# A change to a kernel

A Trainium2 kernel in raw Bass. Each change is traced through the code before it is run; then its result is given, and at the end why.

## The inputs

From the reference program:

~~~python
D_MODEL = 1024
BATCH = 1
SEQ = 256
DEPTH = 1
CHUNK = 64
N_MEM = 256
EPS = 1e-6
SB_HEADS = 8
SB_HEAD_DIM = 64
SB_WIDTH = SB_HEADS * SB_HEAD_DIM
SB_Q_BLOCK = 128
GDN_HEADS = 4
GDN_HEAD_DIM = 128
GDN_WIDTH = GDN_HEADS * GDN_HEAD_DIM
CONV_WIDTH = 4
X_HEADS = 4
X_HEAD_DIM = D_MODEL // X_HEADS
PEER_HEADS = 8
PEER_KEYS = 128
PEER_EXPERTS = PEER_KEYS * PEER_KEYS
PEER_TOPK = 16
PEER_QDIM = 256
PEER_TOKEN_BLOCK = 128
IN_SPLIT_SIZES = (SB_WIDTH, SB_WIDTH, SB_WIDTH, GDN_WIDTH, GDN_WIDTH, GDN_WIDTH, GDN_WIDTH,
                  GDN_HEADS, GDN_HEADS, D_MODEL, D_MODEL)
IN_COLS = 3 * SB_WIDTH + 4 * GDN_WIDTH + 2 * GDN_HEADS + 2 * D_MODEL
DEPTH_2 = 2
D_FF = 2816
NSA_HEADS = 8
NSA_KV_GROUPS = 2
HEAD_DIM = 64
NSA_WIDTH = NSA_HEADS * HEAD_DIM
KV_WIDTH = NSA_KV_GROUPS * HEAD_DIM
CMP_BLOCK = 32
CMP_STRIDE = 16
CMP_HIDDEN = 128
SLC_BLOCK = 64
RATIO = SLC_BLOCK // CMP_STRIDE
SLC_TOP_N = 16
WINDOW = 512
Q_BLOCK = 128
FORCE_BONUS = 1e4
CONV_K = 3
def setup_inputs(seed=0):
    out = dict(first_inputs(seed))
    for name, value in second_inputs(seed + 1).items():
        if name != "x":
            out[name + "_2"] = value
    return out
def setup_inputs(seed=0):
    import zlib
    import numpy as np
    out = dict(_drawn_inputs(seed))
    spreads = {}
    factors = {'g_cross': 3.41,
     'l0_cmp_pe_k_2': 8.0,
     'l1_ffn1_post_g_2': 2.889,
     'l1_w_dec1_2': 8.0,
     'l1_w_dec2_2': 8.0,
     'l1_k_k_2': 2.915,
     'l1_lnx_b_2': 5.228,
     'l1_ffn2_pre_g_2': 3.286,
     'l1_ffn2_post_g_2': 4.484}
    for name, (base, spread) in spreads.items():
        noise = np.random.default_rng([zlib.crc32(name.encode()), seed]).standard_normal(out[name].shape)
        drawn = base * np.exp(spread * noise) if base else spread * noise
        out[name] = __import__('jax').numpy.asarray(drawn.astype(out[name].dtype))
    for name, factor in factors.items():
        out[name] = (out[name] * factor).astype(out[name].dtype)
    return out
~~~

## The kernel

This version passes the check below. Parts that the changes do not touch are left out, as marked.

~~~python
from contextlib import ExitStack
import numpy as np
import concourse.bass as bass
from concourse import mybir
F32 = mybir.dt.float32
F32R = mybir.dt.float32r
U32 = mybir.dt.uint32
ACT = mybir.ActivationFunctionType
ALU = mybir.AluOpType
AX = mybir.AxisListType
P = 128
D = 1024
T = 256
KT = D // P
TB = T // P
# ... lines 16 to 19 left out
X_HEADS, X_DIM = 4, 256
# ... lines 21 to 28 left out
N_CMP = (T - CMP_BLOCK) // CMP_STRIDE + 1
CONV2_TAPS = 3
NSA_CHUNKS = 4 + 4 + 2 + 2 + 12
RW_HEADS, RW_DIM = 16, 64
# ... lines 33 to 39 left out
LEVELS = 7
# ... lines 41 to 74 left out
    tiles["level0"] = (s // 2 == t // 2) & (s < t)
# ... lines 76 to 78 left out
    for tb in range(TB):
# ... lines 80 to 88 left out
        self.bank, self.names = bank, {}
# ... lines 90 to 95 left out
        self.engine, self.semaphore, self.count = engine, semaphore, 0
# ... lines 97 to 103 left out
        sb = lambda name, slots, dtype: ctx.enter_context(nc.sbuf_tensor(name, [P, slots, CHUNK], dtype))
# ... lines 105 to 142 left out
def product(pe, out, lhs, rhs, start, stop):
# ... lines 144 to 146 left out
class Kernel:
# ... lines 148 to 157 left out
        self.ps = ctx.enter_context(nc.psum_tensor("ps", [P, 8, 512], F32))
# ... lines 159 to 161 left out
        self.xn = self.sbuf(ctx, "x_normed", KT, T)
# ... lines 163 to 165 left out
    def pair(self, ctx, name, *shape):
        return Pair(self.sbuf(ctx, f"{name}_high", *shape, dtype=F32R), self.sbuf(ctx, f"{name}_low", *shape, dtype=F32R))
    def const(self, name):
        return self.consts[:, CONST_ROWS.index(name), :]
    def column(self, name, tile):
        at, _ = COLUMN_AT[name]
# ... lines 172 to 182 left out
def over(ap, n):
    return ap.unsqueeze(1).broadcast_to([ap.shape[0], n, ap.shape[1]])
def load_constants(k, mem):
    S, stale = k.stage()
    with k.nc.Block() as block:
        @block.sync
        def _(sp):
            sp.dma_start(k.x[:, :, :], k.dram["x"]).then_inc(S["loads"], 16)
            sp.dma_start(k.columns[:, :], k.dram["columns"]).then_inc(S["loads"], 16)
            sp.dma_start(k.consts[:, 0:2, :], k.dram["consts"][:, 0:2, :]).then_inc(S["loads"], 16)
            k.w.load_ahead(sp, 0, -SPLIT)
            sp.dma_start(k.consts[:, 2:, :], k.dram["consts"][:, 2:, :]).then_inc(k.consts_loaded, 16)
            sp.dma_start(mem[:, :, :], k.dram["mem"]).then_inc(k.consts_loaded, 16)
            sp.wait_ge(S["loads"], 48)
def keep_warm(k, pe, n, bank):
    for _ in range(n):
        pe.matmul(k.ps[:, bank, 0:T], k.const("identity"), k.consts[:, 0:2, :].rearrange("p a n -> p (a n)"),
                  start=True, stop=True)
def rmsnorm(k, src, gain, dst, residual=False, parts=None):
    S, stale = k.stage()
    with ExitStack() as ctx:
        squares = k.sbuf(ctx, "squares", KT, T)
        scale, table_load = k.sbuf(ctx, "scale", 2, T), k.sbuf(ctx, "table_load", 1)
        def low_part(engine, q):
            part = slice(2 * q, 2 * q + 2)
# ... lines 208 to 210 left out
        with k.nc.Block() as block:
            @block.sync
            def _(sp):
                clear(sp, stale)
                sp.wait_ge(k.consts_loaded, 32)
            @block.scalar
            def _(act):
                act.activation(squares[:, 0:4, :], src[:, 0:4, :], ACT.Square).then_inc(S["squares_ready"], 1)
                act.activation(table_load[:, :], k.const("ones")[:, 0:1], ACT.Sqrt)
                k.w.round_high(act, k.w.taken)
                act.wait_ge(S["mean_ready"], 1)
                act.activation(scale[:, 1, :], scale[:, 0, :], ACT.Sqrt).then_inc(S["root_ready"], 1)
                if parts:
                    for q in range(4):
                        part = slice(2 * q, 2 * q + 2)
                        act.wait_ge(S["normed"], 2 * q + 2)
                        act.activation(parts.high[:, part, :], dst[:, part, :], ACT.Copy).then_inc(S["high_ready"], 1)
            @block.gpsimd
            def _(pool):
                if parts:
                    for q in (0, 1):
                        low_part(pool, q)
            @block.tensor
            def _(pe):
                pe.wait_ge(S["tiles_added"], 1)
                pe.matmul(k.ps[:, 7, 0:T], k.const("ones"), squares[:, 0, :], start=True, stop=True)\
                  .then_inc(S["sum_ready"], 1)
# ... lines 238 to 277 left out
        for tb in range(TB):
# ... lines 279 to 283 left out
        last = product(pe, k.ps[:, bank, 0:T], tiles[:, t, :], moving[:, t, :], start=t == 0, stop=t == KT - 1)
    last.then_inc(k.w.used, 1)
def project_from(k, src, dst, parts, add):
    S, stale = k.stage()
    first = k.w.taken
    with k.nc.Block() as block:
        @block.sync
        def _(sp):
            clear(sp, stale)
            k.w.load_ahead(sp, first, KT)
        @block.scalar
        def _(act):
            for part in (slice(0, 4), slice(4, 8)) if src is not None else ():
                act.activation(parts.high[:, part, :], src[:, part, :], ACT.Copy).then_inc(S["high_ready"], 1)
            for i in range(KT):
                k.w.round_high(act, first + i + 1)
        @block.tensor
        def _(pe):
            for i in range(KT):
                if i >= 4:
                    pe.wait_ge(S["tile_out"], i - 3)
                tiles = k.w.arrived(pe)
                for t in range(KT):
                    if i == 0 and t % 4 == 0 and src is not None:
                        pe.wait_ge(S["low_ready"], t // 4 + 1)
                    last = product(pe, k.ps[:, i % 4, 0:T], tiles[:, t, :], parts[:, t, :],
                                   start=t == 0, stop=t == KT - 1)
                last.then_inc(k.w.used, 1)
        @block.vector
        def _(v):
            for half, part in enumerate((slice(0, 4), slice(4, 8)) if src is not None else ()):
                v.wait_ge(S["high_ready"], half + 1)
                v.tensor_tensor(parts.low[:, part, :], src[:, part, :], parts.high[:, part, :].bitcast(F32),
                                ALU.subtract).then_inc(S["low_ready"], 1)
# ... lines 318 to 325 left out
def project_in(k, m):
    S, stale = k.stage()
# ... lines 328 to 334 left out
    with k.nc.Block() as block:
        @block.sync
        def _(sp):
            clear(sp, stale)
            sp.dma_start(m["w_ba"][:, :, :], k.dram["w_ba"]).then_inc(S["small_loaded"], 16)
            sp.dma_start(m["rows"][:, :], k.dram["gdn_rows"]).then_inc(S["small_loaded"], 16)
            k.w.load_ahead(sp, first, ALL)
        @block.tensor
        def _(pe):
            for i in range(ALL):
# ... lines 345 to 360 left out
                if i == SUMS_AFTER:
                    pe.wait_ge(S["beta_in"], 1)
                    pe.wait_ge(S["decay_in"], 1)
                    pe.wait_ge(S["values_out"], TB)
# ... lines 365 to 369 left out
        def _(v):
# ... lines 371 to 413 left out
            for i in range(ALL):
# ... lines 415 to 417 left out
                elif i == COPIED - 1:
                    for tb in range(TB):
                        v.tensor_copy(m["sb_v"][:, tb, :], k.ps[:, 4 + tb, :]).then_inc(S["values_out"], 1)
# ... lines 421 to 432 left out
        def _(act):
# ... lines 434 to 452 left out
            for group in range(3):
                part = y[:, 4 * group:4 * group + 4, :]
                act.activation(part, part, ACT.Silu).then_inc(S["silu"], 1)
# ... lines 456 to 469 left out
def stick_breaking(k, m):
    S, stale = k.stage()
    H, SEG = SB_HEADS, 3 * P
# ... lines 473 to 477 left out
        def half(h):
            return slice(64 * (h % 2), 64 * (h % 2) + 64)
        with k.nc.Block() as block:
            @block.sync
            def _(sp):
                clear(sp, stale)
# ... lines 484 to 534 left out
                own.did(v.tensor_copy(mask[:, 0:P], k.const("strict")))
                own.did(v.tensor_copy(mask[:, P:T], k.const("ones")))
                own.did(v.tensor_copy(mask[:, T:SEG], k.const("strict")))
# ... lines 538 to 557 left out
    return ap.rearrange("p h (n two b) -> p h n two b", two=2, b=1 << level)[:, :, :, int(odd), :]
def block_columns(ap, level, odd):
    return ap.rearrange("p (n two b) -> p n two b", two=2, b=1 << level)[:, :, int(odd), :]
HALVES = (slice(0, 64), slice(64, 128))
# ... lines 562 to 576 stand in the diff
            pe.wait_ge(S["inverse_started"], min(i + 3, groups))
        else:
            pe.wait_ge(S["inverse_updated"], i - groups + 1)
        if i >= 2:
            pe.wait_ge(S["product_masked"], i - 1)
        for h in range(size):
            out = k.ps[:, 3 * (i % 2), 64 * h:64 * h + 64]
            if level < LEVELS - 1:
                for part in HALVES:
                    last = pe.matmul(out[part, :], lt[:, g, h, part], x[:, g, h, part], start=True, stop=True)
            else:
                last = pe.matmul(out[64:128, :], lt[:, g, h, 64:128], x[:, g, h, 0:64], start=True, stop=True)
        last.then_inc(S["product_ready"], 1)
    product_step(0)
    for i in range(n):
# ... lines 592 to 595 left out
        if i >= 2:
            pe.wait_ge(S["inverse_updated"], i - 1)
# ... lines 598 to 611 left out
def invert_scalar(k, act, S, x, groups):
    size = x.shape[2]
    for g in range(groups):
        act.wait_ge(S["level0_transposed"], g + 1)
        act.activation(x[:, g, :, :], k.ps[:, 3 * (g % 2), 0:P * size].rearrange("p (h n) -> p h n", n=P),
                       ACT.Copy).then_inc(S["inverse_started"], 1)
def clear_updates(k, v, own, size):
    for bank in (1, 4):
        own.did(v.memset(k.ps[:, bank:bank + 2, 0:64 * size], 0.0))
    own.settle()
def level0(k, v, own, S, lt, u, g):
    size = u.shape[2]
    own.did(v.scalar_tensor_tensor(u[:, g, :, :], lt[:, g, :, :], -1.0, over(k.const("level0"), size),
# ... lines 625 to 631 stand in the diff
        v.wait_ge(S["product_ready"], i + 1)
        if i >= 2:
            v.wait_ge(S["updates_ready"], i - 1)
        src = k.ps[:, 3 * (i % 2), 0:64 * size].rearrange("p (h n) -> p h n", n=64)
        if level < LEVELS - 1:
            ins = v.tensor_tensor(pc[:, i % 2, :, :], src, over(inner_mask(k, level), size), ALU.mult)
        else:
            ins = v.tensor_copy(pc[64:128, i % 2, :, :], src[64:128, :, :])
        ins.then_inc(S["product_masked"], 1)
    mask_product(0)
    for i in range(n):
        g, level = i % groups, 1 + i // groups
        if i + 1 < n:
            mask_product(i + 1)
        v.wait_ge(S["updates_ready"], i + 1)
        if level < LEVELS - 1:
# ... lines 648 to 657 stand in the diff
def gdn_chunks(k, m):
    S, stale = k.stage()
    H = GDN_HEADS
    q, kk, vv = (lambda h: m["qkv"][:, h, :]), (lambda h: m["qkv"][:, 4 + h, :]), (lambda h: m["qkv"][:, 8 + h, :])
    with ExitStack() as ctx:
        sb = lambda name, *shape: k.sbuf(ctx, name, *shape)
# ... lines 664 to 668 left out
        lt, qk_t = sb("lt", 2, H, P), sb("qk_t", 2, H, P)
        x, pc = sb("inverse", 4, 2, P), sb("product", 2, 2, 64)
# ... lines 671 to 675 left out
        q_dec, state = sb("q_dec", H, P), sb("state", H, P)
        with k.nc.Block() as block:
            @block.sync
            def _(sp):
                clear(sp, stale)
            @block.tensor
            def _(pe):
                for tb in range(TB):
                    tok = slice(P * tb, P * tb + P)
# ... lines 685 to 687 left out
                    for h in range(H):
# ... lines 689 to 691 left out
                        pe.matmul(k.ps[:, 2, cols], kk(h)[:, tok], kk(h)[:, tok], start=True, stop=True)
                        pe.matmul(k.ps[:, 3, cols], kk(h)[:, tok], q(h)[:, tok], start=True, stop=True)
                    pe.matmul(k.ps[:, 4, 0:H], k.const("upto"), m["decay"][:, 1, tb, :],
                              start=True, stop=True).then_inc(S["scores_ready"], 1)
                for tb in range(TB):
                    tok = slice(P * tb, P * tb + P)
                    if tb:
                        pe.wait_ge(S["tokens_out"], tb)
                    for h in range(H):
                        cols = slice(P * h, P * h + P)
                        pe.transpose(k.ps[:, 6, cols], kk(h)[:, tok], k.const("identity"))
                        last = pe.transpose(k.ps[:, 7, cols], vv(h)[:, tok], k.const("identity"))
# ... lines 704 to 709 stand in the diff
                for h in range(H):
                    cols = slice(P * h, P * h + P)
                    pe.matmul(k.ps[:, 0, cols], inverse_t[:, 0, h, :], v_beta[:, 0, h, :], start=True, stop=True)
                    pe.matmul(k.ps[:, 1, cols], inverse_t[:, 1, h, :], v_beta[:, 1, h, :], start=True, stop=True)
                    last = pe.matmul(k.ps[:, 2, cols], k_beta[:, 1, h, :], inverse_t[:, 1, h, :], start=True, stop=True)
                last.then_inc(S["solved"], 1)
# ... lines 716 to 730 left out
                last.then_inc(S["outputs_ready"], 1)
            @block.scalar
            def _(act):
# ... lines 734 to 741 left out
                act.wait_ge(S["solved"], 1)
                act.activation(uu[:, 0, :, :], four(k.ps[:, 0, :]), ACT.Copy)
                act.activation(uu[:, 1, :, :], four(k.ps[:, 1, :]), ACT.Copy)
                act.activation(w_t[:, :, :], four(k.ps[:, 2, :]), ACT.Copy).then_inc(S["solution_out"], 1)
                act.wait_ge(S["state_ready"], 1)
                act.activation(state[:, :, :], four(k.ps[:, 4, :]), ACT.Copy).then_inc(S["state_out"], 1)
                act.activation(m["o_gdn"][:, :, 0:P], four(k.ps[:, 3, :]), ACT.Copy)
                act.wait_ge(S["outputs_ready"], 1)
# ... lines 750 to 774 left out
                    own.did(v.tensor_tensor(qk_t[:, tb, :, :], qk_t[:, tb, :, :], over(k.const("upto"), H), ALU.mult))
                    own.settle()
                    v.tensor_tensor(lt[:, tb, :, :], lt[:, tb, :, :], over(k.const("strict"), H), ALU.mult)\
# ... lines 778 to 800 left out
    S, stale = k.stage()
# ... lines 802 to 806 left out
            def _(sp):
                clear(sp, stale)
            @block.scalar
            def _(act):
                act.activation(sq[:, :, :], o[:, :, :], ACT.Square).then_inc(S["squares"], 1)
                act.wait_ge(S["means"], 4)
                act.activation(sq[:, :, :], sq[:, :, :], ACT.Sqrt).then_inc(S["roots"], 1)
            @block.tensor
            def _(pe):
                pe.wait_ge(S["squares"], 1)
                for i in range(4):
                    pe.matmul(k.ps[:, i, 0:T], k.const("ones"), sq[:, i, :], start=True, stop=True)\
                      .then_inc(S["sums"], 1)
# ... lines 820 to 833 left out
def merge_branches(k, m, merged):
    S, stale = k.stage()
    first = k.w.taken
    with ExitStack() as ctx:
        part = k.sbuf(ctx, "gated", 2, T)
        with k.nc.Block() as block:
            @block.sync
            def _(sp):
                clear(sp, stale)
                k.w.load_ahead(sp, first, KT)
# ... lines 844 to 879 left out
            def _(act):
                for b, src in enumerate((m["o_sb"], m["o_gdn"])):
                    act.activation(m["parts"].high[:, 4 * b:4 * b + 4, :], src[:, :, :], ACT.Copy)\
                       .then_inc(S["high_ready"], 1)
                for i in range(KT):
                    k.w.round_high(act, first + i + 1)
                    act.wait_ge(S["tile_merged"], i + 1)
                    act.activation(merged.high[:, i, :], k.xn[:, i, :], ACT.Copy).then_inc(S["merged_high"], 1)
def token_mixer(k):
    with ExitStack() as ctx:
        sb = lambda name, *shape: k.sbuf(ctx, name, *shape)
# ... lines 891 to 894 left out
        with ExitStack() as early:
            eb = lambda name, *shape: k.sbuf(early, name, *shape)
# ... lines 897 to 905 left out
        project_from(k, None, k.x, merged, add=True)
def cross_attention(k, mem):
    with ExitStack() as ctx:
        q, kk = k.sbuf(ctx, "xq", KT, T), k.sbuf(ctx, "xk", KT, T)
        v_tok = k.sbuf(ctx, "xv", TB, D)
# ... lines 911 to 915 left out
        project_from(k, None, k.x, parts, add=True)
def cross_project(k, q, kk, v_tok, parts, mem_parts):
    S, stale = k.stage()
# ... lines 919 to 921 left out
        def _(sp):
            clear(sp, stale)
            k.w.load_ahead(sp, first, 3 * KT)
        @block.tensor
        def _(pe):
            for i in range(2 * KT):
                if i >= 4:
                    pe.wait_ge(S["copied"], i - 3)
                feature_tiles(k, pe, i % 4, parts if i < KT else mem_parts, k.w.arrived(pe))
            for i in range(KT):
                token_chunk(k, pe, mem_parts, i, 4 * P)
        @block.scalar
        def _(act):
            for i in range(3 * KT):
                k.w.round_high(act, first + i + 1)
        @block.vector
        def _(v):
            for i in range(3 * KT):
                v.wait_ge(k.w.used, first + i + 1)
                if i < 2 * KT:
                    out = q[:, i, :] if i < KT else kk[:, i - KT, :]
                    v.tensor_copy(out, k.ps[:, i % 4, 0:T]).then_inc(S["copied"], 1)
                elif i % 4 == 3:
                    n = (i - 2 * KT) // 4
                    for tb in range(TB):
                        v.tensor_copy(v_tok[:, tb, 512 * n:512 * n + 512], k.ps[:, 4 + 2 * n + tb, :])
                k.w.split_low(v, first + i + 1)
def cross_heads(k, q, kk, v_tok, parts):
    S, stale = k.stage()
    N = X_HEADS * TB
    with ExitStack() as ctx:
# ... lines 953 to 955 left out
        with k.nc.Block() as block:
            @block.sync
            def _(sp):
                clear(sp, stale)
            @block.tensor
            def _(pe):
                for i in range(N):
                    h, tb = i // TB, i % TB
                    if i >= 4:
                        pe.wait_ge(S["scores_out"], i - 3)
# ... lines 966 to 978 left out
                for h in range(X_HEADS):
                    pe.wait_ge(S["transposed_out"], TB * (h + 1))
                    for c in range(2):
# ... lines 982 to 987 left out
                        last.then_inc(S["outputs_ready"], 1)
            @block.vector
            def _(v):
# ... lines 991 to 997 left out
                for i in range(N):
                    v.wait_ge(S["scores_out"], i + 1)
# ... lines 1000 to 1014 left out
            def _(act):
                for i in range(N):
                    act.wait_ge(S["max_ready"], i + 1)
                    act.activation(p[:, i, :], k.ps[:, i % 4, 0:T], ACT.Exp, bias=top[:, i:i + 1],
                                   scale=X_DIM ** -0.5, accum_out=total[:, i:i + 1])\
                       .then_inc(S["scores_out"], 1)
                for n in range(KT):
                    act.wait_ge(S["outputs_ready"], n + 1)
                    act.activation(parts.high[:, n, :], k.ps[:, 6 + n % 2, 0:T], ACT.Copy)\
                       .then_inc(S["high_ready"], 1)
def peer(k):
    with ExitStack() as ctx:
        sb = lambda name, *shape, dtype=F32: k.sbuf(ctx, name, *shape, dtype=dtype)
# ... lines 1028 to 1044 left out
class Route:
    def __init__(self, k, ctx):
        H, K = PEER_HEADS, TOPK
        sb = lambda name, *shape, dtype=F32: k.sbuf(ctx, name, *shape, dtype=dtype)
# ... lines 1049 to 1060 left out
def peer_experts(k, ctx, parts):
    S, stale = k.stage()
    first = k.w.taken
    N, K = 2 * PEER_HEADS, TOPK
# ... lines 1065 to 1067 left out
    sb = lambda name, *shape, dtype=F32: k.sbuf(ctx, name, *shape, dtype=dtype)
# ... lines 1069 to 1078 left out
    with k.nc.Block() as block:
        @block.sync
        def _(sp):
            clear(sp, stale)
            sp.dma_start(keys[:, :, :], k.dram["subkeys"]).then_inc(S["keys_loaded"], 16)
            k.w.load_ahead(sp, first, N)
# ... lines 1085 to 1197 left out
        def _(v):
# ... lines 1199 to 1243 left out
            def add_features(tb):
                for half in range(2):
                    v.wait_ge(S["features_ready"], 2 * tb + half + 1)
                    part = k.x[:, 4 * half:4 * half + 4, P * tb:P * tb + P]
# ... lines 1248 to 1274 left out
def ffn(k, name):
    S, stale = k.stage()
# ... lines 1277 to 1279 left out
    with ExitStack() as ctx:
        sb = lambda name, *shape: k.sbuf(ctx, name, *shape)
        x_parts, h_parts = k.pair(ctx, "moving", KT, T), k.pair(ctx, "hidden", 2, T)
        gate, up, hidden = sb("gate", 2, T), sb("up", 2, T), sb("hidden_full", 2, T)
        squares, y, scale = sb("squares", KT, T), sb("ffn_out", KT, T), sb("inverse_rms", 3, T)
# ... lines 1285 to 1291 left out
        with k.nc.Block() as block:
            @block.sync
            def _(sp):
                clear(sp, stale)
                k.w.load_ahead(sp, first, 3 * FT)
# ... lines 1297 to 1336 left out
            def _(act):
                for half in range(2):
                    part = slice(4 * half, 4 * half + 4)
# ... lines 1340 to 1402 left out
            def _(pool):
                pool.wait_ge(S["inverse_ready"], 2)
                add_output(pool, Steps(pool, S["pool_steps"]), slice(6, 8))
def nsa_mixer(k):
    with ExitStack() as ctx:
        sb = lambda name, *shape: k.sbuf(ctx, name, *shape)
# ... lines 1409 to 1419 left out
def nsa_project(k, m):
    S, stale = k.stage()
# ... lines 1422 to 1424 left out
    with k.nc.Block() as block:
        @block.sync
        def _(sp):
            clear(sp, stale)
            sp.dma_start(m["w_g"][:, :, :], k.dram["w_g"]).then_inc(S["small_loaded"], 16)
            sp.dma_start(m["pos"][:, :, :], k.dram["cmp_pos"]).then_inc(S["cmp_loaded"], 16)
            sp.dma_start(m["w1"][:, :, :, :], k.dram["cmp_w1"]).then_inc(S["cmp_loaded"], 16)
            sp.dma_start(m["w2"][:, :, :], k.dram["cmp_w2"]).then_inc(S["cmp_loaded"], 16)
            k.w.load_ahead(sp, first, NSA_CHUNKS)
            sp.wait_ge(S["cmp_loaded"], 48)
# ... lines 1435 to 1451 left out
        def _(act):
            for i in range(NSA_CHUNKS):
                k.w.round_high(act, first + i + 1)
                if i == GATES_BEFORE:
                    act.wait_ge(S["gates_ready"], 1)
                    act.activation(m["gates"][:, :, :], k.ps[:, 6, 0:48].rearrange("p (b n) -> p b n", b=TB),
                                   ACT.Sigmoid)
        @block.vector
        def _(v):
            for i in range(NSA_CHUNKS):
                v.wait_ge(k.w.used, first + i + 1)
                src = k.ps[:, ring(i) % 4, 0:T]
# ... lines 1464 to 1479 left out
    S, stale = k.stage()
    TAPS = CMP_STRIDE
    with ExitStack() as ctx:
        sb = lambda name, *shape: k.sbuf(ctx, name, *shape)
# ... lines 1484 to 1488 left out
            def _(sp):
                clear(sp, stale)
# ... lines 1491 to 1523 left out
            def _(act):
                for kv in range(2):
                    act.wait_ge(S["hidden_ready"], kv + 1)
                    act.activation(hidden[:, 2 * kv:2 * kv + 2, :],
                                   k.ps[:, kv, 0:NSA_GROUPS * N_CMP].rearrange("p (g n) -> p g n", n=N_CMP),
                                   ACT.Gelu_apprx_tanh).then_inc(S["gelus"], 1)
def nsa_heads(k, m):
    S, stale = k.stage()
    N = NSA_HEADS * TB
    CMP = 2 * T
    with ExitStack() as ctx:
# ... lines 1535 to 1544 left out
        with k.nc.Block() as block:
            @block.sync
            def _(sp):
                clear(sp, stale)
            @block.tensor
            def _(pe):
                for i in range(N):
                    h, tb, keys, half, j, tok = at(i)
# ... lines 1553 to 1561 left out
                for i in range(N + 1):
                    if i < N:
                        h, tb, keys, half, j, tok = at(i)
# ... lines 1565 to 1571 left out
                        pe.transpose(k.ps[0:N_CMP, 2 + i % 2, 0:P], p[:, i, CMP:CMP + N_CMP],
                                     k.const("identity")).then_inc(S["transposed"], 1)
                    if i:
                        n = i - 1
                        h, tb, keys, half, j, tok = at(n)
# ... lines 1577 to 1585 left out
                        last.then_inc(S["outputs_ready"], 1)
            @block.vector
            def _(v):
                own = Steps(v, S["vector_steps"])
                for i in range(N):
                    h, tb, keys, half, j, tok = at(i)
# ... lines 1592 to 1607 left out
                for i in range(N):
                    h, tb, keys, half, j, tok = at(i)
# ... lines 1610 to 1616 left out
                    for b in range(2):
                        part = p[:, i, T * b:T * b + keys]
                        v.tensor_scalar(part, part, total[:, i, b + 1:b + 2], None, ALU.mult)
                    part = p[:, i, CMP:CMP + N_CMP]
                    v.tensor_scalar(part, part, total[:, i, 0:1], None, ALU.mult).then_inc(S["probs_ready"], 1)
            @block.scalar
            def _(act):
                for i in range(N):
                    h, tb, keys, half, j, tok = at(i)
# ... lines 1626 to 1630 left out
                for i in range(N + 1):
                    if i < N:
                        h, tb, keys, half, j, tok = at(i)
                        act.wait_ge(S["transposed"], i + 1)
                        if i >= 4:
                            act.wait_ge(S["outputs_ready"], i - 3)
# ... lines 1637 to 1641 left out
                    if i:
                        h, tb, keys, half, j, tok = at(i - 1)
                        act.wait_ge(S["outputs_ready"], i)
# ... lines 1645 to 1661 left out
def rwkv_mixer(k):
    with ExitStack() as ctx:
        sb = lambda name, *shape: k.sbuf(ctx, name, *shape)
        m = {"v_tok": sb("v_tok", TB, D), "g": sb("rwkv_g", KT, T), "bonus": sb("bonus", KT, T),
             "ar": sb("a_and_r", KT, TB, 2, P), "bk": sb("b_and_k", 2, KT, T), "carry": sb("carry", KT)}
        m |= {"a": m["bk"][:, 0, :, :], "k": m["bk"][:, 1, :, :], "r": m["ar"][:, :, :, 1, :]}
        with ExitStack() as early:
            eb = lambda name, *shape: k.sbuf(early, name, *shape)
            m |= {"sig": eb("decay_sigmoid", KT, T), "v": eb("rwkv_v", KT, T)}
            with ExitStack() as shifted:
                m["h"] = k.sbuf(shifted, "h_shifted", KT, T + 1)
                rmsnorm(k, k.x, "l1_mix_pre_g_2", m["h"][:, :, 1:T + 1])
                rwkv_project(k, m)
# ... lines 1675 to 1681 stand in the diff
            parts = k.pair(late, "moving", KT, T)
            rwkv_norm(k, m, parts)
            project_from(k, None, m["g"], parts, add=False)
        rmsnorm(k, m["g"], "l1_mix_post_g_2", k.x, residual=True)
def rwkv_project(k, m):
    S, stale = k.stage()
# ... lines 1688 to 1697 left out
    with ExitStack() as ctx:
        sb = lambda name, *shape: k.sbuf(ctx, name, *shape)
# ... lines 1700 to 1705 left out
        with k.nc.Block() as block:
            @block.sync
            def _(sp):
                clear(sp, stale)
                for n, name in enumerate(LORAS):
                    sp.dma_start(down[n][:, :, :], k.dram[f"w_{name}1"]).then_inc(S["lora_loaded"], 16)
                    sp.dma_start(up[n][0:width[n], :], k.dram[f"w_{name}2"]).then_inc(S["lora_loaded"], 16)
                k.w.load_ahead(sp, first, 3 * KT)
            @block.vector
            def _(v):
# ... lines 1716 to 1730 left out
                def make_low(name):
                    n = PARTS.index(name)
                    v.wait_ge(S["high_ready"], n + 1)
                    v.tensor_tensor(mix[n % 2].low[:, :, :], full[BUFFER[name]], mix[n % 2].high[:, :, :].bitcast(F32),
                                    ALU.subtract).then_inc(S["low_ready"], 1)
# ... lines 1736 to 1777 left out
            def _(act):
                def make_high(name):
# ... lines 1780 to 1783 left out
                    act.activation(mix[n % 2].high[:, :, :], full[BUFFER[name]], ACT.Copy).then_inc(S["high_ready"], 1)
                make_high("r")
                make_high("k")
                for c in range(3 * KT):
                    act.wait_ge(k.w.used, first + c + 1)
                    src, t = k.ps[:, c % 4, 0:T], c % KT
                    if c < KT:
                        src, out = src.rearrange("p (b n) -> p b n", b=TB), m["r"][:, t, :, :]
                    else:
                        out = m["k" if c < 2 * KT else "v"][:, t, :]
                    act.activation(out, src, ACT.Copy).then_inc(S["copied"], 1)
# ... lines 1795 to 1797 left out
                    if c in DOWN_AFTER:
                        n = DOWN_AFTER[c]
                        act.wait_ge(S["mix_used"], n + 1)
                        act.activation(hidden[0:width[n], n, :], k.ps[0:width[n], 4, 0:T],
                                       (ACT.Tanh, ACT.Sigmoid, ACT.Copy)[n]).then_inc(S["hidden_ready"], 1)
                    if c - 1 in DOWN_AFTER:
                        n = DOWN_AFTER[c - 1]
                        for t in range(KT):
                            act.wait_ge(S["lora_ready"], KT * n + t + 1)
                            src = k.ps[:, 5 + (KT * n + t) % 3, 0:T]
# ... lines 1808 to 1815 left out
    return v.tensor_copy(spread[0:RW_HEADS, :, :], k.const("identity")[0:RW_HEADS, 0:RW_HEADS].unsqueeze(2)
                         .broadcast_to([RW_HEADS, RW_HEADS, RW_DIM]))
def spread_rows(k, pe, spread, rows, bank):
    for t in range(KT):
        last = pe.matmul(k.ps[:, bank + t // 2, T * (t % 2):T * (t % 2) + T],
                         spread[0:RW_HEADS, 2 * t:2 * t + 2, :].rearrange("p h n -> p (h n)"),
                         rows[0:RW_HEADS, :], start=True, stop=True)
    return last
def rwkv_prepare(k, m):
    S, stale = k.stage()
    RATE = -float(np.exp(-0.5))
    with ExitStack() as ctx:
        sb = lambda name, *shape: k.sbuf(ctx, name, *shape)
        kk, squares, rk, run = sb("kk", KT, T), sb("squares", KT, T), sb("r_times_k", KT, T), k.xn
        before, inverse = sb("decay_before", KT, T), sb("inverse_decay", KT, T)
# ... lines 1831 to 1834 left out
        ar = m["ar"]
        with k.nc.Block() as block:
            @block.sync
            def _(sp):
                clear(sp, stale)
            @block.vector
            def _(v):
# ... lines 1842 to 1850 left out
                own.did(v.tensor_tensor(m["carry"][:, :], run[:, :, P - 1], run[:, :, P + 63], ALU.add))
                own.did(v.tensor_copy(middle[:, :, :], c4(run[:, :, :])[:, :, :, 63]))
                own.settle()
                own.did(v.tensor_tensor(m["carry"][:, :], m["carry"][:, :], middle[:, :, 0], ALU.subtract))
# ... lines 1855 to 1874 left out
                v.reciprocal(norm[0:RW_HEADS, 1, :], norm[0:RW_HEADS, 0, :]).then_inc(S["inverses"], 1)
# ... lines 1876 to 1880 left out
                    own.did(v.tensor_tensor(two(kk, q), two(kk, q), k.ps[:, 4 + q, :], ALU.mult))
                own.settle()
                own.did(v.tensor_tensor(m["a"], m["a"], kk[:, :, :], ALU.mult))
# ... lines 1884 to 1890 stand in the diff
                pool.tensor_tensor(before[:, :, :], run[:, :, :], m["sig"][:, :, :], ALU.subtract)\
                    .then_inc(S["before_ready"], 1)
                pool.wait_ge(S["exps_ready"], 3)
                pool.wait_ge(S["rk_ready"], KT)
                pool.tensor_tensor(ar[:, :, :, 1, :], m["r"], c4(run[:, :, :]), ALU.mult)
                pool.tensor_tensor(m["k"], m["k"], inverse[:, :, :], ALU.mult)
            @block.scalar
            def _(act):
# ... lines 1899 to 1902 left out
                act.activation(inverse[:, :, :], run[:, :, :], ACT.Exp, scale=-RATE).then_inc(S["inverse_exp"], 1)
                act.activation(m["carry"][:, :], m["carry"][:, :], ACT.Exp, scale=RATE)
                act.wait_ge(S["norms"], 1)
                act.activation(norm[0:RW_HEADS, 0, :], norm[0:RW_HEADS, 0, :], ACT.Sqrt).then_inc(S["roots"], 1)
                act.wait_ge(S["before_ready"], 1)
                act.activation(before[:, :, :], before[:, :, :], ACT.Exp, scale=RATE).then_inc(S["exps_ready"], 1)
                act.wait_ge(S["inverse_exp"], 1)
                act.activation(run[:, :, :], run[:, :, :], ACT.Exp, scale=RATE).then_inc(S["exps_ready"], 2)
# ... lines 1911 to 1924 left out
def rwkv_transpose(k, m):
    S, stale = k.stage()
    jobs = [(m["v"], m["v_tok"][:, tb, :], tb) for tb in range(TB)] + \
           [(m["bk"][:, i, :, :], m["bk_tok"][:, i, :], 0) for i in range(2)]
    with k.nc.Block() as block:
        @block.sync
        def _(sp):
            clear(sp, stale)
        @block.tensor
        def _(pe):
            for n, (src, _, tb) in enumerate(jobs):
                for half in range(2):
                    for t in range(4):
                        last = pe.transpose(k.ps[:, 2 * n + half, P * t:P * t + P],
                                            src[:, 4 * half + t, P * tb:P * tb + P], k.const("identity"))
                    last.then_inc(S["transposed"], 1)
        @block.gpsimd
        def _(pool):
# ... lines 1943 to 1949 stand in the diff
                    v.wait_ge(S["transposed"], 2 * n + half + 1)
                    v.tensor_copy(dst[:, 512 * half:512 * half + 512], k.ps[:, 2 * n + half, :])
def rwkv_chunks(k, m):
    with ExitStack() as ctx:
        sb = lambda name, *shape: k.sbuf(ctx, name, *shape)
# ... lines 1955 to 1973 stand in the diff
            clear(sp, stale)
# ... lines 1975 to 2061 stand in the diff
    with ExitStack() as ctx:
        sb = lambda name, *shape: k.sbuf(ctx, name, *shape)
        squares, spread, norm = sb("squares", KT, T), sb("spread", RW_HEADS, RW_DIM), sb("norms", 2, T)
        pair = lambda tile, q: tile[:, 2 * q:2 * q + 2, :]
        with k.nc.Block() as block:
            @block.sync
            def _(sp):
                clear(sp, stale)
# ... lines 2070 to 2084 left out
            def _(act):
# ... lines 2086 to 2094 left out
                act.activation(norm[0:RW_HEADS, 0, :], norm[0:RW_HEADS, 0, :], ACT.Sqrt).then_inc(S["roots"], 1)
                for q in range(4):
                    act.wait_ge(S["gated"], q + 1)
                    act.activation(pair(parts.high, q), pair(y, q), ACT.Copy).then_inc(S["high_ready"], 1)
            @block.vector
            def _(v):
# ... lines 2101 to 2113 left out
                v.reciprocal(norm[0:RW_HEADS, 1, :], norm[0:RW_HEADS, 0, :]).then_inc(S["inverses"], 1)
# ... lines 2115 to 2123 left out
                for q in range(4):
                    v.tensor_tensor(pair(y, q), pair(y, q), pair(m["g"], q), ALU.mult).then_inc(S["gated"], 1)
# ... lines 2126 to 2129 left out
    S, stale = k.stage()
    with k.nc.Block() as block:
        @block.sync
        def _(sp):
            clear(sp, stale)
            sp.dma_start(k.dram["out"], k.x[:, :, :]).then_inc(k.output_stored, 16)
            sp.wait_ge(k.output_stored, 16)
# ... lines 2137 to 2168 left out
def layouts(a):
# ... lines 2170 to 2203 left out
    groups = lambda c: np.concatenate([c[:, :64], c[:, :64], c[:, 64:], c[:, 64:]], axis=1)
# ... lines 2205 to 2237 left out
~~~

## The check

Each version is built for the chip and then run in the instruction-level simulator with its race detector on. The run must end, and the outputs must be finite and agree with the reference within bounds. A version can fail by a data race, a semaphore race, a deadlock, NaN or inf, wrong values, a read of memory that it has not written, or a refusal by the build. The simulator fills memory that was never written with NaN and refuses most reads of bytes that still belong to an earlier tile. The race detector takes semaphore waits and drains, with what follows from them, as order. Queue order serves between TensorE's matmuls and transposes, except in the row-tile case below; on another engine it does not order a compute instruction's write after an earlier compute instruction's read, whatever the distance. It also counts as data races, when nothing orders them, two engines on one PSUM bank and 32-partition quadrant, reads included; two matmuls from different row tiles of one tiling mode into one bank and quadrant; and two Pool instructions in which different Q7 cores both read or both write the same 16 partitions, the cores being counted from each operand's start partition. A wait on an engine's compute instruction covers its earlier compute instructions. Most reads of SBUF or PSUM bytes last written under another tensor's name are refused, padding included.

## Change 1, to the kernel above

~~~diff
--- before.py
+++ after.py
@@ -562,15 +562,16 @@
 def inner_mask(k, level):
     first = level - (level - 1) % 2
     return k.const(f"inner{first}")[:, 64 * (level - first):64 * (level - first) + 64]
-def invert_tensor(k, pe, S, lt, x, u, pc, groups):
-    n, size = (LEVELS - 1) * groups, u.shape[2]
+def start_tensor(k, pe, S, u, groups):
     for g in range(groups):
         pe.wait_ge(S["level0"], g + 1)
         if g >= 2:
             pe.wait_ge(S["inverse_started"], g - 1)
-        for h in range(size):
+        for h in range(u.shape[2]):
             last = pe.transpose(k.ps[:, 3 * (g % 2), P * h:P * h + P], u[:, g, h, :], k.const("identity"))
         last.then_inc(S["level0_transposed"], 1)
+def invert_tensor(k, pe, S, lt, x, u, pc, groups):
+    n, size = (LEVELS - 1) * groups, u.shape[2]
     def product_step(i):
         g, level = i % groups, 1 + i // groups
         if i < groups:
@@ -625,7 +626,7 @@
                                    ALU.mult, ALU.mult))
     own.settle()
     v.tensor_tensor(u[:, g, :, :], u[:, g, :, :], over(k.const("identity"), size), ALU.add).then_inc(S["level0"], 1)
-def invert_vector(k, v, S, x, u, pc, groups):
+def invert_vector(k, v, S, x, u, pc, groups, negative=False):
     n, size = (LEVELS - 1) * groups, u.shape[2]
     def mask_product(i):
         level = 1 + i // groups
@@ -648,10 +649,10 @@
             for odd, (dst, bank) in enumerate(((x, 1), (u, 2))):
                 part = level_columns(dst[:, g, :, :], level, odd)
                 src = k.ps[:, 3 * (i % 2) + bank, 0:64 * size].rearrange("p (h n b) -> p h n b", h=size, b=1 << level)
-                last = v.tensor_tensor(part, part, src, ALU.subtract)
+                last = v.tensor_tensor(part, part, src, ALU.add if negative else ALU.subtract)
         else:
             last = v.tensor_scalar(u[0:64, g, :, 64:128], k.ps[0:64, 3 * (i % 2) + 2, 0:64 * size]
-                                   .rearrange("p (h n) -> p h n", n=64), -1.0, None, ALU.mult)
+                                   .rearrange("p (h n) -> p h n", n=64), 1.0 if negative else -1.0, None, ALU.mult)
         last.then_inc(S["inverse_updated"], 1)
 def four(ap):
     return ap.rearrange("p (h n) -> p h n", h=4)
@@ -704,6 +705,7 @@
                     last.then_inc(S["tokens_ready"], 1)
                 pe.wait_ge(S["scores_read"], TB)
                 keep_warm(k, pe, 6, 0)
+                start_tensor(k, pe, S, u, 4)
                 invert_tensor(k, pe, S, lt_groups, x, u, pc, 4)
                 pe.wait_ge(S["tokens_out"], TB)
                 pe.wait_ge(S["inverse_updated"], 4 * (LEVELS - 1))
@@ -1675,7 +1677,7 @@
             rwkv_prepare(k, m)
             m["bk_tok"] = m["sig"][:, :, :].rearrange("p k n -> p (k n)").rearrange("p (i d) -> p i d", i=2)
             m["scores"] = eb("scores_t", RW_HEADS, 4, P)
-            m["quad_mask"] = eb("quad_mask", 4, P)
+            m["quad_mask"] = eb("quad_mask", 8, P)
             rwkv_transpose(k, m)
             rwkv_chunks(k, m)
         with ExitStack() as late:
@@ -1884,7 +1886,7 @@
                 v.wait_ge(S["exps_ready"], 3)
                 v.tensor_tensor(ar[:, :, :, 0, :], c4(kk[:, :, :]), c4(before[:, :, :]), ALU.mult)
                 own.settle()
-                v.tensor_tensor(m["a"], m["a"], inverse[:, :, :], ALU.mult)
+                v.scalar_tensor_tensor(m["a"], m["a"], -1.0, inverse[:, :, :], ALU.mult, ALU.mult)
             @block.gpsimd
             def _(pool):
                 pool.wait_ge(S["run_ready"], 1)
@@ -1943,7 +1945,7 @@
             pool.memset(m["scores"][:, :, :, :], 0.0)
         @block.vector
         def _(v):
-            for i, name in enumerate(("strict", "upto", "strict", "upto")):
+            for i, name in enumerate(("strict", "upto") * 2 + ("level0",) * 4):
                 v.tensor_copy(m["quad_mask"][:, i, :], k.const(name))
             for n, (_, dst, _) in enumerate(jobs):
                 for half in range(2):
@@ -1955,19 +1957,22 @@
         m["inverse"], m["inverse_t"] = sb("inverse", 4, 4, P), sb("inverse_t", 4, 4, P)
         m["product"] = sb("product", 2, 4, 64)
         free = m["v"][:, :, :].rearrange("p k n -> p (k n)")
-        m["rhs"] = free[:, 0:D].rearrange("p (i h n) -> p i h n", i=2, n=RW_DIM)
+        m["rhs"] = free[:, 0:D].rearrange("p (h n) -> p h n", n=RW_DIM)
         m["x"] = free[:, D:2 * D].rearrange("p (h n) -> p h n", n=RW_DIM)
-        m["state"] = sb("rwkv_state", KT, RW_DIM)
+        m["state"] = sb("rwkv_state", KT, 2 * RW_DIM)
         m["values"] = sb("values_part", KT, P)
         for tb in range(TB):
             rwkv_chunk(k, m, tb)
 def rwkv_chunk(k, m, tb):
     S, stale = k.stage()
-    H, W = RW_HEADS, RW_DIM
+    H, W, GROUPS = RW_HEADS, RW_DIM, 4
+    BANKS = (0, 3, 6, 7)
     tok = slice(P * tb, P * tb + P)
     sc, x, u = m["scores"], m["inverse"], m["inverse_t"]
     lt = sc[:, :, 0, :].rearrange("p (g h) n -> p g h n", h=4)
     half = lambda h: slice(64 * (h % 2), 64 * (h % 2) + 64)
+    last_level = GROUPS * (LEVELS - 2)
+    solved = lambda h: k.ps[:, 6 + h // 8, W * (h % 8):W * (h % 8) + W]
     with k.nc.Block() as block:
         @block.sync
         def _(sp):
@@ -1975,87 +1980,108 @@
         @block.tensor
         def _(pe):
             for h in range(H):
-                if h >= 2:
-                    pe.wait_ge(S["scores_out"], h - 1)
+                if h >= 4:
+                    pe.wait_ge(S["scores_out"], h - 3)
                 ar = m["ar"][half(h), h // 2, tb, :, :].rearrange("p a n -> p (a n)")
                 for i in range(2):
-                    last = pe.matmul(k.ps[:, 6 + h % 2, T * i:T * i + T], m["bk"][half(h), i, h // 2, tok], ar,
+                    last = pe.matmul(k.ps[:, BANKS[h % 4], T * i:T * i + T], m["bk"][half(h), i, h // 2, tok], ar,
                                      start=True, stop=True)
                 last.then_inc(S["scores_ready"], 1)
             pe.wait_ge(S["scores_out"], H)
-            for h in range(H):
-                out = k.ps[:, 6 + h % 2, W * (h // 2):W * (h // 2) + W]
-                last = pe.matmul(out, sc[:, h, 2, :], m["v_tok"][:, tb, W * h:W * h + W], start=True, stop=tb == 0)
+            for j in range(KT):
+                pair = k.ps[:, 6 + j // 4, P * (j % 4):P * (j % 4) + P]
                 if tb:
-                    last = pe.matmul(out, m["ar"][half(h), h // 2, tb, 0, :], m["state"][half(h), h // 2, :],
-                                     start=False, stop=True)
+                    pe.matmul(pair, m["ar"][:, j, tb, 0, :], m["state"][:, j, :], start=True, stop=False,
+                              skip_group_check=True)
+                for h in (2 * j, 2 * j + 1):
+                    for part in HALVES:
+                        last = pe.matmul(solved(h)[part, :], sc[:, h, 2, part], m["v_tok"][:, tb, W * h:W * h + W],
+                                         start=tb == 0, stop=True, skip_group_check=True)
             last.then_inc(S["rhs_ready"], 1)
+            start_tensor(k, pe, S, u, GROUPS)
             pe.wait_ge(S["rhs_out"], 1)
-            for h in range(H):
-                j = h // 2
-                out = k.ps[half(h), 6 + j // 4, P * (j % 4):P * (j % 4) + P]
-                last = pe.matmul(out, m["v_tok"][:, tb, W * h:W * h + W], sc[:, h, 3, :], start=True, stop=tb == 0)
+            for j in range(KT):
+                pair = k.ps[:, 6 + j // 4, P * (j % 4):P * (j % 4) + P]
                 if tb:
-                    last = pe.matmul(out, m["state"][half(h), j, :], m["ar"][half(h), j, tb, 1, :],
-                                     start=False, stop=True)
+                    pe.matmul(pair, m["state"][:, j, :], m["ar"][:, j, tb, 1, :], start=True, stop=False,
+                              skip_group_check=True)
+                for h in (2 * j, 2 * j + 1):
+                    last = pe.matmul(pair[half(h), :], m["v_tok"][:, tb, W * h:W * h + W], sc[:, h, 3, :],
+                                     start=tb == 0, stop=True, skip_group_check=True)
             last.then_inc(S["values_ready"], 1)
-            invert_tensor(k, pe, S, lt, x, u, m["product"], 4)
-            pe.wait_ge(S["inverse_updated"], 4 * (LEVELS - 1))
-            for h in range(H):
-                last = pe.matmul(k.ps[:, 2 + h // 8, W * (h % 8):W * (h % 8) + W], u[:, h // 4, h % 4, :],
-                                 m["rhs"][:, h % 2, h // 2, :], start=True, stop=True)
-            last.then_inc(S["x_ready"], 1)
-            pe.wait_ge(S["x_out"], 1)
-            for h in range(H):
-                j = h // 2
-                out = k.ps[half(h), 4 + j // 4, P * (j % 4):P * (j % 4) + P]
-                last = pe.matmul(out, m["x"][:, h, :], sc[:, h, 1, :], start=True, stop=True)
-            last.then_inc(S["outputs_ready"], 1)
+            invert_tensor(k, pe, S, lt, x, u, m["product"], GROUPS)
+            pe.wait_ge(S["values_out"], 1)
+            for g in range(GROUPS):
+                pe.wait_ge(S["inverse_updated"], last_level + g + 1)
+                for h in range(4 * g, 4 * g + 4):
+                    for part in HALVES:
+                        last = pe.matmul(solved(h)[part, :], u[:, g, h % 4, part], m["rhs"][:, h, :],
+                                         start=True, stop=True)
+                last.then_inc(S["x_ready"], 1)
+            for g in range(GROUPS):
+                pe.wait_ge(S["x_out"], g + 1)
+                for h in range(4 * g, 4 * g + 4):
+                    j = h // 2
+                    last = pe.matmul(k.ps[half(h), 1 + 3 * (j // 4), P * (j % 4):P * (j % 4) + P], m["x"][:, h, :],
+                                     sc[:, h, 1, :], start=True, stop=True)
+                last.then_inc(S["outputs_ready"], 1)
             if tb == 0:
-                pe.wait_ge(S["values_out"], 1)
                 for h in range(H):
-                    out = k.ps[half(h), 6, W * (h // 2):W * (h // 2) + W]
+                    out = k.ps[half(h), 0, W * (h // 2):W * (h // 2) + W]
                     pe.matmul(out, m["bk_tok"][:, 0, W * h:W * h + W], m["x"][:, h, :], start=True, stop=False)
                     last = pe.matmul(out, m["bk_tok"][:, 1, W * h:W * h + W], m["v_tok"][:, 0, W * h:W * h + W],
                                      start=False, stop=True)
                 last.then_inc(S["state_ready"], 1)
         @block.scalar
         def _(act):
+            act.wait_ge(S["rhs_ready"], 1)
+            for i in range(2):
+                last = act.activation(m["rhs"][:, 8 * i:8 * i + 8, :].rearrange("p h n -> p (h n)"), k.ps[:, 6 + i, :],
+                                      ACT.Copy)
+            last.then_inc(S["rhs_out"], 1)
+            invert_scalar(k, act, S, x, GROUPS)
             act.wait_ge(S["values_ready"], 1)
             for i in range(2):
                 last = act.activation(m["values"][:, 4 * i:4 * i + 4, :], four(k.ps[:, 6 + i, :]), ACT.Copy)
             last.then_inc(S["values_out"], 1)
-            invert_scalar(k, act, S, x, 4)
-            act.wait_ge(S["x_ready"], 1)
-            for i in range(2):
-                last = act.activation(m["x"][:, 8 * i:8 * i + 8, :].rearrange("p h n -> p (h n)"), k.ps[:, 2 + i, :],
-                                      ACT.Copy, scale=-1.0)
-            last.then_inc(S["x_out"], 1)
+            for g in range(GROUPS):
+                act.wait_ge(S["x_ready"], g + 1)
+                act.activation(m["x"][:, 4 * g:4 * g + 4, :].rearrange("p h n -> p (h n)"),
+                               k.ps[:, 6 + g // 2, T * (g % 2):T * (g % 2) + T], ACT.Copy).then_inc(S["x_out"], 1)
+        @block.gpsimd
+        def _(pool):
+            for g in range(GROUPS):
+                pool.tensor_copy(u[:, g, :, :], over(k.const("identity"), 4)).then_inc(S["identities"], 1)
+            if tb == 0:
+                pool.memset(m["state"][:, :, :], 0.0).then_inc(S["state_cleared"], 1)
         @block.vector
         def _(v):
             own = Steps(v, S["vector_steps"])
             clear_updates(k, v, own, 4)
             for h in range(H):
                 v.wait_ge(S["scores_ready"], h + 1)
-                v.copy_predicated(sc[:, h, :, :], m["quad_mask"][:, :, :].bitcast(U32), four(k.ps[:, 6 + h % 2, :]))\
+                v.copy_predicated(sc[:, h, :, :], m["quad_mask"][:, 0:4, :].bitcast(U32), four(k.ps[:, BANKS[h % 4], :]))\
                  .then_inc(S["scores_out"], 1)
                 if h % 4 == 3:
+                    g = h // 4
                     v.wait_ge(S["scores_out"], h + 1)
-                    level0(k, v, own, S, lt, u, h // 4)
-            v.wait_ge(S["rhs_ready"], 1)
-            for i in range(2):
-                last = v.tensor_copy(m["rhs"][:, i, :, :].rearrange("p h n -> p (h n)"), k.ps[:, 6 + i, :])
-            last.then_inc(S["rhs_out"], 1)
-            invert_vector(k, v, S, x, u, m["product"], 4)
-            v.wait_ge(S["outputs_ready"], 1)
+                    v.wait_ge(S["identities"], g + 1)
+                    v.copy_predicated(u[:, g, :, :], m["quad_mask"][:, 4:8, :].bitcast(U32), lt[:, g, :, :])\
+                     .then_inc(S["level0"], 1)
+            invert_vector(k, v, S, x, u, m["product"], GROUPS, negative=True)
             v.wait_ge(S["values_out"], 1)
-            for i in range(2):
-                v.tensor_tensor(k.xn[:, 4 * i:4 * i + 4, tok], m["values"][:, 4 * i:4 * i + 4, :],
-                                four(k.ps[:, 4 + i, :]), ALU.add)
+            for g in range(GROUPS):
+                v.wait_ge(S["outputs_ready"], g + 1)
+                v.tensor_tensor(k.xn[:, 2 * g:2 * g + 2, tok], m["values"][:, 2 * g:2 * g + 2, :],
+                                k.ps[:, 1 + 3 * (g // 2), T * (g % 2):T * (g % 2) + T].rearrange("p (j n) -> p j n", j=2),
+                                ALU.add)
             if tb == 0:
                 v.wait_ge(S["state_ready"], 1)
-                v.tensor_tensor(m["state"][:, :, :], k.ps[:, 6, :].rearrange("p (k n) -> p k n", n=W),
-                                m["carry"][:, :].unsqueeze(2).broadcast_to([P, KT, W]), ALU.mult)
+                v.wait_ge(S["state_cleared"], 1)
+                for q, part in enumerate(HALVES):
+                    v.tensor_tensor(m["state"][part, :, 64 * q:64 * q + 64],
+                                    k.ps[part, 0, :].rearrange("p (k n) -> p k n", n=W),
+                                    m["carry"][part, :].unsqueeze(2).broadcast_to([64, KT, W]), ALU.mult)
 def rwkv_norm(k, m, parts):
     S, stale = k.stage()
     y = k.xn
~~~

### Trace

1. The hunks, in order.
- The level-0 transposes move into `start_tensor` (banks 0, 3); `gdn_chunks` calls it before `invert_tensor`.
- `invert_vector` gains `negative`.
- `quad_mask` grows to 8 rows, rows 4:8 copied from `level0`.
- `m["a"]` is negated in `rwkv_prepare`.
- `rhs` becomes [16, 64]; `state` becomes [KT, 128], block diagonal.
- PE: scores in banks 0, 3, 6, 7; rhs and values in banks 6/7 with new start flags; the solve per group into `solved(h)`; outputs in banks 1/4; state in bank 0.
- ACT copies rhs, values and x, the last per group. Pool writes identities into `u` and zeroes `state`. Vector builds level 0 by `copy_predicated` and adds outputs per group.

2. GDN. The sequence on PE is unchanged and `negative` defaults to False, so its instructions are the same.

3. Signs. With b negated, `lt` and `sc[:, h, 1, :]` are negated. The old level 0 was I − lt·mask; the new one is the identity with the negated `lt` copied under the `level0` mask (s < t, so the diagonal stays 1), which is equal. The product from `lt` and `x` flips sign, so the updates are added, and the last level uses 1.0. The old x was −U·rhs and met +b; the new x is U·rhs and meets −b in outputs and in `bk_tok[:, 0]`. The products agree.

4. Score ring. Head h writes `BANKS[h % 4]` after `scores_out` ≥ h − 3: h = 4 waits for 1 (head 0 read from bank 0), h = 15 waits for 12 (head 11 read from bank 7). Heads alternate between row halves, but neighbours use different banks and reuse of a bank stands behind the wait. `clear_updates` touches banks 1, 2, 4, 5 only. The ring holds.

5. Level 0. `v.wait_ge(S["identities"], g + 1)` orders the Pool write of `u[:, g]` before the predicated write; `scores_out` ≥ h + 1 orders the read of `lt`. All `quad_mask` rows are written in `rwkv_transpose`, an earlier block. The Pool memset of `state` reaches the vector write through `state_cleared`.

6. rhs for tb = 0. After `scores_out` ≥ 16, each head writes its own 64 columns in two partition halves with start=True and nothing accumulates. ACT reads banks 6, 7 after `rhs_ready`, and PE rewrites them only after `rhs_out`. `start_tensor` writes banks 0, 3, whose score reads ended at `scores_out` = 16.

7. rhs and values for tb = 1. For pair j the state matmul has start=True on all 128 partitions, columns 128(j % 4) onward; heads 2j, 2j + 1 add with start=False at columns 64(h % 8): j = 5 gives bank 7, columns 128:256, and h = 10, 11 give 128 and 192. The Trainium skill page "PSUM — Partial Sum Buffer" states that a starting matmul clears bits, not data, over the bank. Pair j is complete before pair j + 1 starts, so no open sum loses its bits. All operands now contract over 128 partitions, so no row tiles mix. These sums are right, but they run only in the second block.

8. The solve, tb = 0. PE waits `values_out` ≥ 1, so ACT has left banks 6, 7. Then for each g:
`pe.wait_ge(S["inverse_updated"], last_level + g + 1)`, with last_level = 4·5 = 20, so 21, 22, 23, 24, matching the last-level steps i = 20 to 23. The writes by group:
- g = 0: h 0–3, bank 6, columns 0:256, `x_ready` = 1.
- g = 1: h 4–7, bank 6, columns 256:512, `x_ready` = 2.
- g = 2: bank 7, columns 0:256; g = 3: bank 7, columns 256:512.
ACT runs `act.wait_ge(S["x_ready"], g + 1)` and reads `k.ps[:, 6 + g // 2, T * (g % 2):T * (g % 2) + T]`, all 128 partitions.

9. Is ACT's read of group 0 in bank 6 ordered with PE's write of group 1 in bank 6? Before group 1, PE waits only for `inverse_updated` ≥ 22. That comes from vector, whose printed waits in `invert_vector` are `product_ready` and `updates_ready`, and none of them follows `x_out`. PE's first wait on `x_out` stands in the next loop, after all four groups. So the write does not follow the read. The read waits only for `x_ready` ≥ 1, so it does not follow the write either. The columns are disjoint, but the same skill page warns that two engines on one bank and quadrant collide even at different addresses, and the check counts this as a data race. The old code signalled `x_ready` once after all 16 heads and had no such overlap. Groups 2 and 3 repeat the fault in bank 7.

10. Can `x_ready` pass over a waited value unobserved? Increments come from one engine, one at a time, and each wait value names one instruction. No semaphore race arises.

11. Outputs. Group g writes bank 1 + 3(j // 4): g = 0 has j = 0, 1 (bank 1, columns 0:256), g = 1 has j = 2, 3 (bank 1, columns 256:512). Vector reads bank 1, columns 0:256 after `outputs_ready` ≥ 1, while PE starts group 1 after `x_out` ≥ 2 only, which ACT raises without regard to vector. This is a second bank conflict of the same kind, repeated in bank 4 for groups 2 and 3. Earlier vector reads of banks 1, 4 are closed by `inverse_updated` ≥ 24.

12. State. The matmuls into bank 0 follow the waits on `x_out` up to 4 and `inverse_updated` ≥ 24, which covers vector's product reads of bank 0. Vector reads after `state_ready`. Each multiply has one PSUM input and one SBUF input at the same partitions, which is legal.

13. Deadlock. ACT's order is rhs copy, `invert_scalar`, values copy. `rhs_ready` precedes `start_tensor` on PE; group 2 of `start_tensor` waits `inverse_started` ≥ 1, which ACT gives after `level0_transposed` ≥ 1; `values_ready` comes after `rhs_out`. No cycle forms.

14. Space. Growth is 2 KiB for `quad_mask` and 2 KiB for `state` per partition; the other allocations are left out, so the total cannot be formed.

15. Forecast. Signs, indices and accumulation flags hold, and no printed line gives a refusal by the build. The first fault met is in the block for tb = 0: ACT's copy of group 0 from bank 6 and PE's solve of group 1 into bank 6 have no ordering on any schedule. The conflict in banks 1 and 4 between vector and PE comes after it. The check is expected to fail with a PSUM bank data race.

Verdict before the run: it fails with a data race (chance of passing: 4 in 100).

### Result

The version failed with a data race.

~~~text
PsumBankConflict: PSUM bank conflict (core 0): Activation READ(ps) and the earlier PE WRITE(ps) both use PSUM bank 6, partitions 0-31, and nothing orders them: the earlier instruction is PE instruction #10631 and engine Activation is only synchronized with PE instructions through #10624.
Prior Instruction I-24135 :  PE Matmult out=[dt.float32@ps_set+3520:[[4096, 64], [1, 64]]] in=[dt.float32@rwkv_v_167_set+448:[[2048, 128], [1, 64]], dt.float32@inverse_t_194_set+896:[[2048, 128], [1, 64]]] start_tensor_calc=True stop_tensor_calc=True tile_size=(128, 64) tile_position=(0, 0) 
Current Instruction I-24224 : ACT Activation wait:S[stage1_13]>=1 out=[dt.float32@rwkv_v_167_set+1024:[[2048, 128], [1, 256]]] in=[dt.float32@ps_set+3072:[[4096, 128], [1, 256]], 0, 1, 0] func=ActivationFunctionType.Copy  update:S[stage1_14]++1
~~~

## Trying a fix

Step 9 found this fault: ACT's read is group 0's copy; PE #10631, `ps` offset 3520, is head 7's solve in bank 6, outside the order through #10624. Step 11's slip needs mending too. Alternating solve banks, waiting before reuse, and separate output banks keep the group hand-over.

~~~diff
--- before.py
+++ after.py
@@ -2014,7 +2014,9 @@
             for g in range(GROUPS):
                 pe.wait_ge(S["inverse_updated"], last_level + g + 1)
+                if g >= 2:
+                    pe.wait_ge(S["x_out"], g - 1)
                 for h in range(4 * g, 4 * g + 4):
                     for part in HALVES:
-                        last = pe.matmul(solved(h)[part, :], u[:, g, h % 4, part], m["rhs"][:, h, :],
+                        last = pe.matmul(k.ps[part, 6 + g % 2, W * (h % 4):W * (h % 4) + W], u[:, g, h % 4, part], m["rhs"][:, h, :],
                                          start=True, stop=True)
                 last.then_inc(S["x_ready"], 1)
@@ -2023,5 +2025,5 @@
                 for h in range(4 * g, 4 * g + 4):
                     j = h // 2
-                    last = pe.matmul(k.ps[half(h), 1 + 3 * (j // 4), P * (j % 4):P * (j % 4) + P], m["x"][:, h, :],
+                    last = pe.matmul(k.ps[half(h), 1 + g + g // 2, P * (j % 2):P * (j % 2) + P], m["x"][:, h, :],
                                      sc[:, h, 1, :], start=True, stop=True)
                 last.then_inc(S["outputs_ready"], 1)
@@ -2048,5 +2050,5 @@
                 act.wait_ge(S["x_ready"], g + 1)
                 act.activation(m["x"][:, 4 * g:4 * g + 4, :].rearrange("p h n -> p (h n)"),
-                               k.ps[:, 6 + g // 2, T * (g % 2):T * (g % 2) + T], ACT.Copy).then_inc(S["x_out"], 1)
+                               k.ps[:, 6 + g % 2, 0:T], ACT.Copy).then_inc(S["x_out"], 1)
         @block.gpsimd
         def _(pool):
@@ -2074,5 +2076,5 @@
                 v.wait_ge(S["outputs_ready"], g + 1)
                 v.tensor_tensor(k.xn[:, 2 * g:2 * g + 2, tok], m["values"][:, 2 * g:2 * g + 2, :],
-                                k.ps[:, 1 + 3 * (g // 2), T * (g % 2):T * (g % 2) + T].rearrange("p (j n) -> p j n", j=2),
+                                k.ps[:, 1 + g + g // 2, 0:T].rearrange("p (j n) -> p j n", j=2),
                                 ALU.add)
             if tb == 0:
~~~

Groups 0 to 3 now solve in banks 6, 7, 6, 7; groups 2 and 3 wait for `x_out` 1 and 2, which ACT raises without needing later PE work. Outputs use banks 1, 2, 4, 5, whose vector reads end at `inverse_updated` 24; the next block clears their update columns again. No allocation grows and no wait cycle forms. The remaining risk is a hidden fault in the second block, especially its mixed-width accumulation, or in left-out lines. Chance of passing: 82 in 100.

The patched version passed the check.

The pass confirms that the patched handovers in banks 6 and 7 and in the output banks satisfy the check, though the patched version was not run on a chip. The patch cures the fault and keeps the per-group handover. Groups 2 and 3 of the solve now wait for ACT's copies of groups 0 and 1. The output-bank hunk was not tested alone. The printed code shows no further place to mend.

## Why change 1 failed

The deciding rule is in the message and in the Trainium skill page "PSUM — Partial Sum Buffer": two engines may not use one bank and quadrant unordered, even at disjoint columns. By that page an overlap on a chip raises a collision error and can corrupt the read (not run). Before the change, `x_ready` and `outputs_ready` were each raised once, after all 16 heads, so no read began while later heads were still being written.

The trace in hindsight. Steps 8 and 9 decided it, by placing groups 0 and 1 in one bank and finding no wait between ACT's read and PE's next writes. Step 11's conflict in banks 1 and 4 was not reached by the failing run; the patched version does not have it, since each output group has its own bank. Step 3's signs leaned on update matmuls that are left out; the patched version changes neither those signs nor step 7's start flags, and it agrees with the reference in the simulator. Step 7's columns 64(h % 8) are right for rhs alone: in values, head h adds on the partitions of `half(h)` over all 128 columns of its pair, which leaves the step's conclusion standing. Step 14's open space total did not stop the build.

To carry over. When one signal after all matmuls into PSUM is split into a signal per group, list the bank of each group and check that the reader of group g shares no bank and quadrant with TensorE's writes for later groups, unless waits, direct or through another engine, put that read before those writes or after them. Disjoint columns do not separate them.
